# A change to a kernel

A Trainium2 kernel in raw Bass. Each change is traced through the code before it is run; then its result is given, and at the end why.

## The inputs

From the reference program:

~~~python
D_MODEL = 1024
BATCH = 1
SEQ = 256
DEPTH = 1
RMS_EPS = 1e-6
NEG_BIG = -1e30
TINY = 1e-20
HG_HEADS = 4
HG_DK = 128
HG_DV = 128
HG_CHUNK = 64
MOBA_HEADS = 4
MOBA_DH = 128
MOBA_BLOCK = 256
MOBA_TOPK = 3
MOBA_Q_CHUNK = 32
DSA_HEADS = 4
DSA_DH = 128
DSA_KV_RANK = 256
IDX_HEADS = 8
IDX_DIM = 64
DSA_TOPK_MAX = 256
DSA_Q_BLOCK = 128
REL_BUCKETS = 32
REL_MAX_DIST = 2048
N_BRANCH = 3
D_FF = ((8 * D_MODEL // 3 + 255) // 256) * 256
HG_W = HG_HEADS * HG_DV
MOBA_W = MOBA_HEADS * MOBA_DH
DSA_W = DSA_HEADS * DSA_DH
IN_SIZES = (HG_HEADS * HG_DK, HG_HEADS * HG_DK, HG_W, HG_W,
            MOBA_W, MOBA_W, MOBA_W,
            DSA_W, DSA_KV_RANK,
            IDX_HEADS * IDX_DIM, IDX_DIM, IDX_HEADS,
            N_BRANCH * D_MODEL)
IN_WIDTH = sum(IN_SIZES)
kernel_name = 'hybrid_hgrn2_moba_dsa_gated_block'
_drawn_inputs = setup_inputs
def setup_inputs(seed: int = 0) -> dict:
    key = jax.random.key(seed)
    ks = jax.random.split(key, 24)
    f32 = jnp.float32
    def nrm(k, shape, scale):
        return jax.random.normal(k, shape, f32) * scale
    def gain(k, shape):
        return 1.0 + 0.05 * jax.random.normal(k, shape, f32)
    return {
        'x': nrm(ks[0], (BATCH, SEQ, D_MODEL), 1.0),
        'w_in': nrm(ks[1], (DEPTH, D_MODEL, IN_WIDTH), D_MODEL ** -0.5),
        'pre_mix_norm': gain(ks[2], (DEPTH, D_MODEL)),
        'post_mix_norm': gain(ks[3], (DEPTH, D_MODEL)),
        'pre_ffn_norm': gain(ks[4], (DEPTH, D_MODEL)),
        'post_ffn_norm': gain(ks[5], (DEPTH, D_MODEL)),
        'hg_lb_logits': nrm(ks[6], (DEPTH, HG_HEADS * HG_DK), 0.5),
        'hg_norm_w': gain(ks[7], (DEPTH, HG_DV)),
        'dsa_kv_norm': gain(ks[8], (DEPTH, DSA_KV_RANK)),
        'dsa_w_uk': nrm(ks[9], (DEPTH, DSA_KV_RANK, DSA_HEADS, DSA_DH), DSA_KV_RANK ** -0.5),
        'dsa_w_uv': nrm(ks[10], (DEPTH, DSA_KV_RANK, DSA_HEADS, DSA_DH), DSA_KV_RANK ** -0.5),
        'idx_k_norm_w': gain(ks[11], (DEPTH, IDX_DIM)),
        'idx_k_norm_b': nrm(ks[12], (DEPTH, IDX_DIM), 0.02),
        'rel_bias': nrm(ks[13], (REL_BUCKETS, MOBA_HEADS + DSA_HEADS), 0.5),
        'w_branch_a': nrm(ks[14], (DEPTH, HG_W, D_MODEL), HG_W ** -0.5),
        'w_branch_b': nrm(ks[15], (DEPTH, MOBA_W, D_MODEL), MOBA_W ** -0.5),
        'w_branch_c': nrm(ks[16], (DEPTH, DSA_W, D_MODEL), DSA_W ** -0.5),
        'w_out': nrm(ks[17], (DEPTH, D_MODEL, D_MODEL), D_MODEL ** -0.5),
        'w_ffn_in': nrm(ks[18], (DEPTH, D_MODEL, 2 * D_FF), D_MODEL ** -0.5),
        'w_ffn_out': nrm(ks[19], (DEPTH, D_FF, D_MODEL), D_FF ** -0.5),
    }
def setup_inputs(seed=0):
    import zlib
    import numpy as np
    out = dict(_drawn_inputs(seed))
    spreads = {}
    factors = {'dsa_kv_norm': 2.813, 'hg_norm_w': 3.543}
    for name, (base, spread) in spreads.items():
        noise = np.random.default_rng([zlib.crc32(name.encode()), seed]).standard_normal(out[name].shape)
        drawn = base * np.exp(spread * noise) if base else spread * noise
        out[name] = __import__('jax').numpy.asarray(drawn.astype(out[name].dtype))
    for name, factor in factors.items():
        out[name] = (out[name] * factor).astype(out[name].dtype)
    return out
~~~

## The kernel

This version passes the check below. Parts that the changes do not touch are left out, as marked.

~~~python
from contextlib import ExitStack
import concourse.bass as bass
import numpy as np
from concourse import mybir
F32 = mybir.dt.float32
F32R = mybir.dt.float32r
U8 = mybir.dt.uint8
ALU = mybir.AluOpType
ACT = mybir.ActivationFunctionType
AX = mybir.AxisListType
P = 128
D = 1024
S = 256
TT = S // P
KT = D // P
H = 4
HW = H * P
NI, DI = 8, 64
RK = 256
RT = RK // P
DFF = 2816
FT = DFF // P
NKEEP = 64
EPS, NEG, TINY = 1e-6, -1e30, 1e-20
TAKEN = -3e38
SCALE = float(P) ** -0.5
ROOT = float(D) ** -0.5
BUCKETS, TW, SKEW = 32, 384, 16
C_HQ, C_HF, C_HI, C_HG, C_MQ, C_MK, C_MV, C_DQ, C_CKV, C_IW_END, C_G = (
    0, 512, 1024, 1536, 2048, 2560, 3072, 3584, 4096, 4936, 4936)
IN_BLOCKS = [("lat", C_CKV, 512), ("idx", C_CKV + 512, C_IW_END - C_CKV - 512), ("dq", C_DQ, 512),
             ("hf", C_HF, 512), ("hq", C_HQ, 512), ("hi", C_HI, 512), ("mq", C_MQ, 512), ("mk", C_MK, 512),
             ("mv", C_MV, 512), ("hg", C_HG, 512)]
# ... lines 34 to 41 stand in the diff
        blocks += [(f"gate{b}{c}", KT, 512) for b in BRANCHES]
        blocks += [(f"branch{b}{c}", H, 512) for b in BRANCHES]
    blocks += [(f"out{c}", KT, 512) for c in range(2)]
    blocks += [("fgu", KT, 512)]
    for j in range(CHUNKS):
        blocks += [(f"fg{j}", KT, 512), (f"fu{j}", KT, 512)]
    blocks += [(f"down{c}", FT, 512) for c in range(2)]
    blocks += [("uk", RT, HW), ("uv", RT, HW)]
    return blocks
BLOCKS = plan_blocks()
BLOCK = {n: b for b, (n, _, _) in enumerate(BLOCKS)}
def plan_units():
    units = []
    for b, (name, n, w) in enumerate(BLOCKS):
        if name == "lat":
            units += [(b + c, kt + k, (w, IN_BLOCKS[1][2])[c]) for kt in (0, n // 2) for c in range(2) for k in range(0, n // 2, 2)]
        elif name == "out0":
            units += [(b + c, kt + k, w) for kt in (0, n // 2) for c in range(2) for k in range(0, n // 2, 2)]
        elif name not in ("idx", "out1"):
            units += [(b, kt, w) for kt in range(0, n, 2)]
        if name == "dq":
            units += [(BLOCK["uk"], 0, HW), (BLOCK["uv"], 0, HW)]
    return units[:-2]
UNITS = plan_units()
OFFSETS = [int(v) for v in np.cumsum([0] + [P * 2 * w for _, _, w in UNITS])]
LAST_UNIT = {BLOCKS[b][0]: u for u, (b, _, _) in enumerate(UNITS)}
FIRST_UNIT = {BLOCKS[b][0]: u for u, (b, _, _) in reversed(list(enumerate(UNITS)))}
NOT_LAST = list(int(v) for v in np.cumsum([kt + 2 != BLOCKS[b][1] for b, kt, _ in UNITS]))
RING, SPLIT = 10, 6
EARLY = 2
BIAS_STORE, BIAS_LOAD = 14, 18
LEVELS = [1, 2, 4, 8, 16, 32, 64]
STRIP = 32
NSTRIP = P // STRIP
IN_STRIP = [w for w in LEVELS if 2 * w <= STRIP]
HALF_STRIP = STRIP // 2
# ... lines 78 to 96 left out
    edges = [0] + [m for m in range(1, S) if bucket[m] != bucket[m - 1]] + [S]
    return [(int(bucket[a]), a, z) for a, z in zip(edges, edges[1:])]
SPREAD = bias_spread()
def constants():
    eye = np.eye(P, dtype=np.float32)
    j, i = np.arange(P)[:, None] % STRIP, np.arange(STRIP)[None, :]
    masks = [((i // (2 * w)) == (j // (2 * w)))[:, np.arange(STRIP) // w % 2 == 1] & ((j // w) % 2 == 0) for w in IN_STRIP]
    strips = np.concatenate(masks + [i == j], axis=1).astype(np.float32)
    hot = np.zeros((BUCKETS + 1, TW), np.float32)
    bucket = bias_runs()
    for m in range(TW):
        dist = S - 1 - m
        hot[bucket[dist] if dist >= 0 else BUCKETS, m] = 1.0
    return eye, np.ascontiguousarray(strips), hot
COLS = {"pre_mix": (0, 8), "lb": (8, 12), "kv_norm": (12, 14), "ik_w": (14, 15), "ik_b": (15, 16)}
NCOLS = 16
def build_block(nc, w_stream, x_in, cols_in, eye_in, levels_in, hot_in, rel_in,
                hg_norm, post_mix, pre_ffn, post_ffn, out):
    ctx = ExitStack()
    with ctx:
        def sb(name, shape, dt=F32, stack=ctx):
# ... lines 118 to 128 stand in the diff
        cols = sb("cols", [P, NCOLS])
        st = sb("st", [P, 160])
        post = sb("post", [P, D])
# ... lines 132 to 138 stand in the diff
        x0 = sb("x0", [P, TT, D], stack=early)
        stage = sb("stage", [P, 3, TT, 512], stack=early)
# ... lines 141 to 147 stand in the diff
        hqT = sb("hqT", [P, H, S], stack=early)
        iqT = hqT
        kT = sb("kT", [P, H, S], stack=early)
        pre = sb("pre", [P, H, S], stack=early)
        qp = sb("qp", [P, H, S], stack=early)
        near = sb("near", [P, H * TT, STRIP], stack=early)
        tri = sb("tri", [P, H, TW], stack=early)
        qT = sb("qT", [P, H, S], stack=early)
        kcT = sb("kcT", [P, H, S], stack=early)
        vc = sb("vc", [P, TT, HW], stack=early)
        mv = sb("mv", [P, TT, HW], stack=early)
        hv = x0[:, 0].rearrange("p (t n) -> p t n", t=TT)
        gw = x0[:, 1].rearrange("p (t n) -> p t n", t=TT)
        bias = sb("bias", [P, 2 * H, S], stack=early)
        prob = sb("prob", [P, H * TW], stack=early)
        probT = sb("probT", [P, H * TW], stack=early)
        rel = sb("rel", [2 * H, BUCKETS], stack=early)
        relu = tmp
        score = sb("score", [P, TW], stack=early)
        work = sb("work", [P, TW], stack=early)
        rel8 = score[0:2 * H]
        top8 = sb("top8", [P, 2, 8], stack=early)
        strips = sb("strips", [P, N_MASKS + STRIP], stack=early)
        lvl = sb("lvl", [P, N_MASKS], U8, stack=early)
        hgn = sb("hgn", [P, P], stack=early)
        early.close()
# ... lines 174 to 198 left out
        raw_loaded = [sem(f"raw_loaded{i}") for i in range(RING)]
        half_loaded = [[sem(f"half_loaded{u}{k}") for k in range(2)] for u in range(EARLY)]
        half_high, half_low = ([[sem(f"half_{n}{u}{k}") for k in range(2)] for u in range(EARLY)] for n in ("high", "low"))
        warm_set, hT_low, first_high, first_low = sem("warm_set"), [sem(f"hT_low{t}") for t in range(TT)], sem("first_high"), sem("first_low")
        high_done, low_done, unit_used = sem("high_done"), sem("low_done"), sem("unit_used")
# ... lines 204 to 211 left out
        tri_zeroed, tri_near = sem("tri_zeroed"), sem("tri_near")
# ... lines 213 to 246 left out
        def wait_unit_used(eng, u):
            b, kt, _ = UNITS[u]
            name, n_kt, _ = BLOCKS[b]
            if kt + 2 == n_kt:
                if name in ("uk", "uv"):
                    wait_job(eng, "kc1" if name == "uk" else "vc1")
# ... lines 253 to 268 left out
        tri3 = tri[:]
        prob3 = prob[:].rearrange("p (h k) -> p h k", h=H)
        probT3 = probT[:].rearrange("p (h k) -> p h k", h=H)
        lvl3 = lvl[:].rearrange("p (l k) -> p l k", l=len(IN_STRIP))
        tri4 = tri[:].rearrange("p h (a k) -> p h a k", k=P)
        def half_kt(ap, t, j):
            return ap[:, 4 * j:4 * j + 4, t * P:(t + 1) * P]
        def token_strip(ap, r, k0=0, n=H):
            v = ap[:, k0:k0 + n, :].rearrange("p k (m c) -> p (k m) c", c=STRIP)
            return v.rearrange("p (m q) c -> p m q c", q=NSTRIP)[:, :, r, :]
        def strip_bank(ps, m=H * TT):
            return ps[:, 0:m * STRIP].rearrange("p (m c) -> p m c", c=STRIP)
        def heads(ap, n=H):
            return ap.rearrange("p (h k) -> p h k", h=n)
        def pair(ap):
            return ap.rearrange("p (k s) -> p k s", k=2)
        def f_tiles(ap, j, t):
            return ap[:, 4 * j + 2 * t:4 * j + 2 * t + 2, :]
        def inp(t, j):
            return tmp[:, j] if t == 0 else probT[:, 512 * j:512 * (j + 1)]
        def final_pieces(t):
            edges = (0, 512, D) if t == 0 else (0, 512, 768, D)
            return [slice(a, z) for a, z in zip(edges, edges[1:])]
        def store_piece(eng, t, k):
            y_rows = out.rearrange("o (t p) d -> p (o t) d", p=P)
# ... lines 294 to 305 stand in the diff
            if k == 3:
                after_job(eng, f"hT{t}0")
            else:
                eng.wait_ge(first_low, 2 * k + t + 1)
        def first_bank(t, k):
            return bank[job_bank(f"hT{t}0")[0]][:, k * P:(k + 1) * P]
        block = ctx.enter_context(nc.Block())
        @block.sync
        def _(sp):
            x_rows = x_in.rearrange("o (t p) d -> p (o t) d", p=P)
            def x_half(t, c):
                sl = slice(c * 512, (c + 1) * 512)
                sp.dma_start(x0[:, t, sl], x_rows[:, t, sl]).then_inc(x_loaded[t][c], 16)
# ... lines 319 to 325 stand in the diff
                for k in range(2):
                    load_half(u, k)
            for u, (b, kt, w) in enumerate(UNITS):
                if u < EARLY:
                    continue
# ... lines 331 to 337 stand in the diff
                    sp.dma_start(rel[:], rel_in.rearrange("b h -> h b"), allow_slow_non_contiguous=True).then_inc(rel_loaded, 16)
                if u == BIAS_STORE:
                    sp.wait_ge(rel_spread, len(SPREAD) + 1)
                    rows = rel8.rearrange("h (o m) -> h o m", o=1).to_broadcast([2 * H, SKEW, TW])
                    sp.dma_start(scratch.rearrange("(h p m) -> h p m", h=2 * H, p=SKEW), rows).then_inc(rel_stored, 16)
                if BIAS_LOAD <= u < BIAS_LOAD + P // SKEW:
                    if u == BIAS_LOAD:
                        sp.wait_ge(rel_stored, 16)
                    q = (u - BIAS_LOAD) * SKEW
                    skewed = bass.AP(scratch.tensor, P - 1 - q, [[TW - 1, SKEW], [SKEW * TW, 2 * H], [1, S]])
                    sp.dma_start(bias[q:q + SKEW], skewed).then_inc(bias_loaded, 16)
                if u == FIRST_UNIT["branch11"] - 1:
                    sp.wait_ge(s["merged"], 4)
                    sp.dma_start(x1[:], x_rows).then_inc(x1_loaded, 16)
                    sp.dma_start(wf, pre_ffn.to_broadcast([P, D])).then_inc(x1_loaded, 16)
                if u == LAST_UNIT["down0"]:
                    sp.wait_ge(s["x1_ready"], TT)
                    sp.dma_start(post[:], post_ffn.to_broadcast([P, D])).then_inc(post_loaded, 16)
            store_piece(sp, 0, 0)
            store_piece(sp, 0, 1)
            store_piece(sp, 1, 0)
            store_piece(sp, 1, 2)
            sp.wait_ge(s["stored"], 16 * 5)
        @block.scalar
        def _(act):
            last = [None]
            n_steps = [0]
            next_unit = [0]
            def did(ins, semaphore=None, value=None):
                if semaphore is None:
                    n_steps[0] += 1
                    semaphore, value = act_step, n_steps[0]
                ins.then_inc(semaphore, 1)
                last[0] = (semaphore, value)
            def settle():
                act.wait_ge(*last[0])
            def high_until(u_end):
                while next_unit[0] <= min(u_end, len(UNITS) - 1):
                    u = next_unit[0]
# ... lines 377 to 383 stand in the diff
            did(act.activation(stat(ZERO), stat(HALF), ACT.Exp))
            def input_high(n, t, j):
                after_job(act, f"hT{t}{j}")
                did(act.activation(half_kt(hTh, t, j), heads(inp(t, j)), ACT.Copy), s["hT_high"], n)
            def high_half(u, k):
                u, sl = half_unit(u, k)
                act.wait_ge(half_loaded[u][k], 16)
                did(act.activation(wh[:, u, sl], raw[:, u, sl], ACT.Copy), half_high[u][k], 1)
            def high_first(t, k):
                if (t, k) == (0, 0):
                    act.wait_ge(cols_loaded, 16)
                if k:
                    wait_first_low(act, t, k - 1)
                else:
                    wait_job(act, f"hT{t}0")
                did(act.activation(first_kt(hTh, t, k), first_bank(t, k), ACT.Copy, scale=cols[:, k:k + 1]), first_high, 2 * k + t + 1)
            high_first(0, 0)
            high_first(1, 0)
            high_first(0, 1)
            high_first(1, 1)
            high_half(0, 1)
# ... lines 405 to 410 left out
            next_unit[0] = EARLY
# ... lines 412 to 431 left out
            def stage_copy(name, slot, w, src_units):
                high_until(src_units)
                act.wait_ge(s["x_rstd"], 1)
                for t in range(TT):
                    ps = wait_block(act, name, t)
                    did(act.activation(stage[:, slot, t, 0:w], ps[:, 0:w], ACT.Copy, scale=stat(X_RS + t)), *block_read(name, t))
# ... lines 438 to 442 left out
            def copy_jobs(jobs, dst):
                for i, name in enumerate(jobs):
                    ps = wait_job(act, name)
                    did(act.activation(dst(i), ps[:, 0:512], ACT.Copy), *job_read(name))
            def flat(ap, i):
                return ap[:, 2 * i:2 * i + 2, :].rearrange("p h t -> p (h t)")
            def copy_block(name, dst):
                for i in range(2):
                    ps = wait_block(act, name, i)
                    did(act.activation(flat(dst, i), ps[:, 0:512], ACT.Copy), *block_read(name, i))
            high_until(12)
            after_job(act, "ckvT")
            did(act.activation(ckvh, ckvT[:], ACT.Copy), s["ckv_high"], 1)
# ... lines 456 to 460 left out
            did(act.activation(row1[:], ps[:, 0:S], ACT.Copy), *job_read("row1"))
# ... lines 462 to 479 left out
            for h in range(H):
                did(act.activation(kT[:, h], kT[:, h], ACT.Copy, scale=stat(OML + h)))
# ... lines 482 to 496 left out
            def probT_copy(kind):
                v = probT[:].rearrange("p (m q c) -> p m q c", q=NSTRIP, c=STRIP)
                for r in range(NSTRIP):
                    ps = wait_job(act, f"{kind}P{r}")
                    did(act.activation(v[:, :, r, :], strip_bank(ps, TW // STRIP), ACT.Copy), *job_read(f"{kind}P{r}"))
            def y_high(jobs, b, k):
                for i, name in enumerate(jobs):
                    ps = wait_job(act, name)
                    did(act.activation(flat(yh[b], i), ps[:, 0:512], ACT.Copy), s["y_high"], 2 * k + i + 1)
            def tokens(name, dst, units):
                high_until(units)
                for t in range(TT):
                    ps = wait_block(act, name, t)
                    did(act.activation(dst[:, t, :], ps[:, 0:512], ACT.Copy, scale=stat(X_RS + t)), *block_read(name, t))
            def normalise(k):
                act.wait_ge(sums_inverted, k + 1)
                for t in range(TT):
                    for h in range(H):
                        row = prob3[:, h, 0:P] if t == 0 else prob3[:, h, P:TW]
                        ins = act.activation(row, row, ACT.Copy, scale=stat(RCP + 8 * k + t * H + h))
# ... lines 517 to 520 left out
            def spread_near():
                act.wait_ge(tri_zeroed, 1)
                after_job(act, "L16")
                for n in range(NSTRIP):
                    sl = slice(n * STRIP, (n + 1) * STRIP)
                    did(act.activation(tri4[sl, :, 0:3:2, sl], near[sl].rearrange("p (h t) k -> p h t k", t=TT), ACT.Copy), tri_near, n + 1)
# ... lines 527 to 563 left out
            for r in range(NSTRIP):
                ps = wait_job(act, f"yaT{r}")
                did(act.activation(token_strip(yh[0], r), strip_bank(ps), ACT.Copy), s["y_high"], 5 + r)
# ... lines 567 to 569 left out
            def m_high(c):
                for t in range(TT):
                    act.wait_ge(s["merged"], 4 * c + TT + t + 1)
                    did(act.activation(f_tiles(mTh, c, t), pair(merged2[:, c, t]), ACT.Copy), s["mT_high"], TT * c + t + 1)
# ... lines 574 to 583 left out
            def h2_high(t):
                for j in range(2):
                    ps = wait_job(act, f"h2T{t}{j}")
                    did(act.activation(half_kt(hTh, t, j), heads(ps[:]), ACT.Copy), s["h2_high"], 2 * t + j + 1)
# ... lines 588 to 610 left out
            def f_high(j):
                for t in range(TT):
                    act.wait_ge(*block_read(f"fu{j}", t))
                    did(act.activation(f_tiles(fT_h, j, t), pair(fa[:, j % 2, t]), ACT.Copy), s["fT_high"], 2 * j + t + 1)
            for j in range(CHUNKS):
                high_until(LAST_UNIT[f"fg{j}"] + 5)
                silu(j)
                if j == 0:
                    ps = wait_job(act, "fT")
                    did(act.activation(f_tiles(fT_h, CHUNKS, 0), pair(ps[:, 0:512]), ACT.Copy), s["fgu_high"], 1)
# ... lines 621 to 624 left out
                for t in range(TT):
                    ps = wait_block(act, f"down{c}", t)
                    settle()
                    did(act.activation(tmp[:, t], ps[:, 0:512], ACT.Square, scale=ROOT, accum_out=stat(DN_P + 2 * t + c)),
                        s["down_squares"], 2 * c + t + 1)
            store_piece(act, 1, 1)
        @block.vector
        def _(dve):
            last = [None]
            n_steps = [0]
            next_unit = [0]
            def did(ins, semaphore=None, value=None):
                if semaphore is None:
                    n_steps[0] += 1
                    semaphore, value = dve_step, n_steps[0]
                ins.then_inc(semaphore, 1)
                last[0] = (semaphore, value)
            def settle():
                if last[0] is not None:
                    dve.wait_ge(*last[0])
            def low_until(u_end):
# ... lines 646 to 653 stand in the diff
            did(dve.memset(qp[:, 0], 1.0), warm_set, 1)
            def scale_input(t, j):
                ps = wait_job(dve, f"hT{t}{j}")
                w4 = cols[:, 4 * j:4 * j + 4].rearrange("p (k o) -> p k o", o=1).to_broadcast([P, 4, P])
                did(dve.tensor_tensor(heads(inp(t, j)), heads(ps[:]), w4, ALU.mult), *job_read(f"hT{t}{j}"))
            def low_half(u, k):
                u, sl = half_unit(u, k)
                dve.wait_ge(half_high[u][k], 1)
                did(dve.tensor_tensor(wl[:, u, sl], raw[:, u, sl], wh[:, u, sl].bitcast(F32), ALU.subtract), half_low[u][k], 1)
            def low_first(t, k):
                dve.wait_ge(first_high, 2 * k + t + 1)
                ins = dve.scalar_tensor_tensor(out=first_kt(hTl, t, k), in0=first_bank(t, k), scalar=cols[:, k:k + 1],
                                               in1=first_kt(hTh, t, k).bitcast(F32), op0=ALU.mult, op1=ALU.subtract)
                if k == 3:
                    did(ins, *job_read(f"hT{t}0"))
# ... lines 669 to 675 stand in the diff
            low_half(0, 0)
            low_first(0, 1)
            low_first(1, 1)
            low_half(0, 1)
            low_first(0, 2)
            low_first(1, 2)
            low_half(1, 0)
            low_first(0, 3)
            low_first(1, 3)
            next_unit[0] = EARLY
            low_until(2)
            scale_input(0, 1)
            low_until(4)
            scale_input(1, 1)
            low_until(5)
            dve.wait_ge(s["hT_high"], 2)
            did(dve.tensor_tensor(half_kt(hTl, 1, 1), heads(inp(1, 1)), half_kt(hTh, 1, 1).bitcast(F32), ALU.subtract), hT_low[1], 1)
            a, b_ = COLS["lb"]
            did(dve.tensor_tensor(stat(ONE, H), cols[:, a:b_], cols[:, a:b_], ALU.subtract), s["lb_delta"], 1)
            low_until(6)
            dve.wait_ge(s["x_squares"], 4)
# ... lines 697 to 704 left out
            did(dve.tensor_tensor(stat(LB, H), stat(OML, H), stat(OML, H), ALU.subtract))
# ... lines 706 to 725 left out
            did(dve.tensor_tensor(ckvl, ckvT[:], ckvh.bitcast(F32), ALU.subtract), s["ckv_low"], 1)
# ... lines 727 to 783 left out
            def level(i):
                w = LEVELS[i]
                ps = wait_job(dve, f"L{w}")
                if w in IN_STRIP:
# ... lines 788 to 791 left out
                    src = ps[:, 0:H * TT * HALF_STRIP].rearrange("p (c g k) -> p c g k", c=H * TT, k=w)
                    did(dve.copy_predicated(upper, mask, src), *job_read(f"L{w}"))
                    return
                if w == STRIP:
                    dve.wait_ge(tri_zeroed, 1)
                for j in range(0, P, 2 * w):
                    src = ps[j:j + w, 0:H * TT * w].rearrange("p (h t k) -> p h t k", h=H, t=TT)
                    ins = dve.tensor_copy(tri4[j:j + w, :, 0:3:2, j + w:j + 2 * w], src)
# ... lines 800 to 803 left out
            for r in range(NKEEP // 8):
                src = score if r == 0 else work
                for t, (a, z) in enumerate(((0, P), (P, TW))):
                    if r:
                        settle()
                    did(dve.max(top8[:, t], src[:, a:z]))
                    settle()
                    did(dve.match_replace(work[:, a:z], top8[:, t], src[:, a:z], TAKEN))
# ... lines 812 to 825 left out
            def logits(pre_, k, head0):
                for i in range(3):
                    ps = wait_job(dve, f"{pre_}l{i}")
                    if i == 0:
                        bs = bias[:, head0:head0 + H, P:S]
                        dst = prob3[:, :, 0:P]
                        src = heads(ps[:])
                    else:
# ... lines 834 to 836 left out
                        src = heads(ps[:], 2)
                    did(dve.scalar_tensor_tensor(out=dst, in0=src, scalar=stat(Q_SCALE + min(i, 1)), in1=bs, op0=ALU.mult, op1=ALU.add), *job_read(f"{pre_}l{i}"))
# ... lines 839 to 857 left out
            def y_low(jobs, b, k):
                for i, name in enumerate(jobs):
                    ps = wait_job(dve, name)
                    dve.wait_ge(s["y_high"], 2 * k + i + 1)
                    did(dve.tensor_tensor(flat(yl[b], i), ps[:, 0:512], flat(yh[b], i).bitcast(F32), ALU.subtract), *job_read(name))
# ... lines 863 to 920 left out
            for r in range(NSTRIP):
                ps = wait_job(dve, f"yaT{r}")
                dve.wait_ge(s["y_high"], 5 + r)
                did(dve.tensor_tensor(token_strip(yl[0], r), strip_bank(ps), token_strip(yh[0], r).bitcast(F32), ALU.subtract), *job_read(f"yaT{r}"))
# ... lines 925 to 948 left out
            def m_low(c):
                for t in range(TT):
                    dve.wait_ge(s["mT_high"], TT * c + t + 1)
                    did(dve.tensor_tensor(f_tiles(mTl, c, t), pair(merged2[:, c, t]), f_tiles(mTh, c, t).bitcast(F32), ALU.subtract), s["mT_low"], TT * c + t + 1)
# ... lines 953 to 963 left out
            def weigh(t, c):
                sl = slice(c * 512, (c + 1) * 512)
                ps = wait_block(dve, f"out{c}", t)
                dve.wait_ge(s["out_squares"], 2 * t + c + 1)
                did(dve.tensor_tensor(mow[:, t, sl], ps[:], pw[:, sl], ALU.mult))
                if c == 0:
                    did(dve.tensor_tensor(mo[:, t, sl], ps[:], post[:, sl], ALU.mult), *block_read(f"out{c}", t))
            def second_input(t):
# ... lines 972 to 977 left out
                for c in range(2):
                    sl = slice(c * 512, (c + 1) * 512)
                    did(dve.scalar_tensor_tensor(out=h2[:, t, sl], in0=mow[:, t, sl], scalar=stat(OUT_RS + t), in1=h2[:, t, sl],
                                                 op0=ALU.mult, op1=ALU.add), s["h2_input"], 2 * t + c + 1)
            def h2_low(t):
                for j in range(2):
                    ps = wait_job(dve, f"h2T{t}{j}")
                    dve.wait_ge(s["h2_high"], 2 * t + j + 1)
                    did(dve.tensor_tensor(half_kt(hTl, t, j), heads(ps[:]), half_kt(hTh, t, j).bitcast(F32), ALU.subtract),
# ... lines 987 to 1024 left out
            def f_low(j):
                for t in range(TT):
                    dve.wait_ge(s["fT_high"], 2 * j + t + 1)
                    did(dve.tensor_tensor(f_tiles(fT_l, j, t), pair(fa[:, j % 2, t]), f_tiles(fT_h, j, t).bitcast(F32), ALU.subtract),
                        s["fT_low"], 2 * j + t + 1)
            for j in range(CHUNKS):
# ... lines 1031 to 1035 left out
                if j == 0:
# ... lines 1037 to 1039 left out
                    did(dve.tensor_tensor(f_tiles(fT_l, CHUNKS, 0), pair(ps[:, 0:512]), f_tiles(fT_h, CHUNKS, 0).bitcast(F32), ALU.subtract),
# ... lines 1041 to 1045 left out
            low_until(len(UNITS))
            dve.wait_ge(post_loaded, 32)
            for c in range(2):
                for t in range(TT):
                    sl = slice(c * 512, (c + 1) * 512)
# ... lines 1051 to 1059 left out
                    did(dve.tensor_tensor(mo[:, t, sl], ps[:], post[:, sl], ALU.mult))
# ... lines 1061 to 1067 left out
        def _(pool):
            last = [None]
            n_steps = [0]
            def did(ins, semaphore=None, value=None):
                if semaphore is None:
                    n_steps[0] += 1
                    semaphore, value = pool_step, n_steps[0]
                ins.then_inc(semaphore, 1)
                last[0] = (semaphore, value)
            def settle():
                pool.wait_ge(*last[0])
            did(pool.memset(stat(HALF, 8), -0.5), half_set, 1)
            did(pool.memset(eye[:], 1.0))
            settle()
            did(pool.affine_select(out=eye[:], in_=eye[:], compare_op=ALU.is_ge, fill=0.0, base=0, pattern=[[-1, P]], channel_multiplier=1))
            settle()
            did(pool.affine_select(out=eye[:], in_=eye[:], compare_op=ALU.is_ge, fill=0.0, base=0, pattern=[[1, P]], channel_multiplier=-1), eye_made, 1)
            u, sl = half_unit(1, 1)
            pool.wait_ge(half_high[1][1], 1)
            did(pool.tensor_tensor(wl[:, u, sl], raw[:, u, sl], wh[:, u, sl].bitcast(F32), ALU.subtract), half_low[1][1], 1)
            pool.wait_ge(s["hT_high"], 1)
            did(pool.tensor_tensor(half_kt(hTl, 0, 1), heads(inp(0, 1)), half_kt(hTh, 0, 1).bitcast(F32), ALU.subtract), hT_low[0], 1)
            did(pool.memset(rel8[:, S:TW], NEG), rel_spread, 1)
# ... lines 1091 to 1097 stand in the diff
                settle()
# ... lines 1099 to 1104 stand in the diff
            rstd(IK_RS, IK_SS, 2, DI, s["ik_rstd"])
            for t in range(TT):
                pool.wait_ge(s["relu_used"], 2 if t == 0 else 6)
                diag = score[:, 0:P] if t == 0 else score[:, 2 * P:TW]
                did(pool.affine_select(out=diag, in_=diag, compare_op=ALU.is_ge, fill=NEG, base=0,
                                       pattern=[[-1, P]], channel_multiplier=1), s["score_ready"], t + 1)
            pool.wait_ge(s["gates_ready"], 1)
            after_block(pool, "hq")
            def halves(ap, w):
                v = ap.rearrange("p h t -> p (h t)").rearrange("p (g two s) -> p g two s", two=2, s=w)
                return v[:, :, 0, :], v[:, :, 1, :]
            did(pool.tensor_tensor(qp[:], hqT[:], pre[:], ALU.mult), s["level_built"], 1)
            for i, w in enumerate(LEVELS):
                g = H * S // (2 * w)
                k_lo, _ = halves(kT[:], w)
                _, q_up = halves(qp[:], w)
                f_lo, f_up = (f[:, :, w - 1:w] for f in halves(pre[:], w))
                wait_job(pool, f"L{w}")
                settle()
                did(pool.tensor_tensor(k_lo, k_lo, f_up.to_broadcast([P, g, w]), ALU.mult))
                did(pool.tensor_tensor(q_up, q_up, f_lo.to_broadcast([P, g, w]), ALU.mult), s["level_built"], i + 2)
# ... lines 1126 to 1130 left out
            def root(dst, src, done, value):
                did(pool.tensor_tensor(stat(dst), stat(src), stat(HALF), ALU.pow), done, value)
# ... lines 1133 to 1142 left out
        def _(pe):
# ... lines 1144 to 1147 left out
                next_job[0] += 1
                b, n = job_bank(name)
                if n:
                    pe.wait_ge(bank_read[b], n)
                return bank[b]
            def end(name, ins):
                ins.then_inc(bank_full[job_bank(name)[0]], 1)
            def lhs_of(name):
                if name.startswith("branch"):
                    b = int(name[6])
                    return yh[b], yl[b]
                if name.startswith("out"):
                    return mTh, mTl
                if name.startswith("down"):
                    return fT_h, fT_l
                return hTh, hTl
            def wait_weights(u):
                pe.wait_ge(low_done, u + 1 - EARLY)
            def products(u, t, ks=(0, 1)):
                b, kt0, w = UNITS[u]
                name, n_kt, _ = BLOCKS[b]
# ... lines 1169 to 1176 stand in the diff
                for k in ks:
                    kt = kt0 + k
                    if name in BY_FEATURE:
                        for i in range(2):
                            h = 2 * t + i
                            for w_, x_ in ((rh, high), (rl, high), (rh, low)):
                                first = kt == i == 0 and w_ is rh and x_ is high
                                final = kt == n_kt - 1 and x_ is low
                                ins = pe.matmul(bank[bk][:, i * S:(i + 1) * S], w_[:, k, h * P:(h + 1) * P], x_[:, kt, :], start=first, stop=final,
                                                skip_group_check=True)
                        continue
                    for lhs, rhs in ((high, rh), (high, rl), (low, rh)):
                        first = kt == 0 and lhs is high and rhs is rh
                        final = kt == n_kt - 1 and lhs is low
                        ins = pe.matmul(bank[bk][:, 0:w], lhs[:, kt, t * P:(t + 1) * P], rhs[:, k], start=first, stop=final)
                if ks[-1] == 0:
                    return
                if kt0 + 2 == n_kt:
                    ins.then_inc(bank_full[bk], 1)
                elif t == TT - 1:
                    ins.then_inc(unit_used, 1)
# ... lines 1198 to 1207 left out
            def transposes(name, sources):
                ps = begin(name)
                for i, src in enumerate(sources):
                    ins = pe.transpose(ps[:, i * P:(i + 1) * P], src, eye[:])
                end(name, ins)
            def strip_transposes(names, sources):
                banks = [begin(n) for n in names]
                for m, src in enumerate(sources):
                    for r, ps in enumerate(banks):
                        rows = slice(r * STRIP, (r + 1) * STRIP)
                        ins = pe.transpose(ps[:, m * STRIP:(m + 1) * STRIP], src[rows], eye[rows, rows])
# ... lines 1219 to 1222 left out
            def all_tiles(src, h0=0):
                return [src[:, t, (h0 + k) * P:(h0 + k + 1) * P] for k in range(4) for t in range(TT)]
            def tiles(src, h0=None):
                return [src[:, t, (h0 + k) * P:(h0 + k + 1) * P] for k in range(2) for t in range(TT)]
# ... lines 1227 to 1232 left out
            def early_products(k):
                b, _, w = UNITS[0]
                u, sl = half_unit(k // 2, k % 2)
                high, low = wh[:, u, sl], wl[:, u, sl]
                pe.wait_ge(half_high[u][k % 2], 1)
                banks = [bank[block_bank(BLOCKS[b][0], t)[0]][:, 0:w] for t in range(TT)]
                for t in range(TT):
                    at = slice(t * P, (t + 1) * P)
                    pe.wait_ge(first_high, 2 * k + t + 1)
                    pe.matmul(banks[t], hTh[:, k, at], high, start=k == 0, stop=False)
                    wait_first_low(pe, t, k)
                    pe.matmul(banks[t], hTl[:, k, at], high, start=False, stop=False)
# ... lines 1245 to 1258 left out
            next_unit[0] = EARLY
# ... lines 1260 to 1265 left out
            products(5, 0)
            pe.wait_ge(hT_low[1], 1)
            products(4, 1)
            products(5, 1)
            next_unit[0] = 6
            units(9)
            pe.wait_ge(s["ckv_ready"], 2)
            transposes("ckvT", [stage[:, 0, t, k * P:(k + 1) * P] for k in range(RT) for t in range(TT)])
            transposes("iqT0", tiles(stage[:, 0], 2))
            units(10)
            after_block(pe, "idx")
            transposes("iqT1", tiles(stage[:, 1], 0))
            pe.wait_ge(s["row1_diag"], TT)
            ps = begin("row1")
            end("row1", pe.matmul(ps[:, 0:S], qp[:, 0, 0:P], diag1, start=True, stop=True))
            units(11)
            pe.wait_ge(s["ckv_low"], 1)
            u = next_unit[0]
            wait_weights(u)
            for i in range(2):
                ps = begin(f"kc{i}")
                for k in range(2):
# ... lines 1288 to 1294 stand in the diff
            u += 1
            wait_weights(u)
            for t in range(TT):
# ... lines 1298 to 1304 stand in the diff
            pe.wait_ge(s["ik_ready"], 4)
            transposes("ikT", [ikn[:, t] for t in range(TT)])
            units(14)
            after_job(pe, "iqT1")
            after_job(pe, "ikT")
            for i in range(0, 6, 2):
                units(15 if i < 4 else 17)
                pair = [begin(f"ix{i}"), begin(f"ix{i + 1}")]
                t, n = INDEXER[i][0], len(INDEXER[i][1])
                w = 512 // n
                for k in range(n):
                    for ps, (_, its_heads) in zip(pair, INDEXER[i:i + 2]):
                        h = its_heads[k]
                        b = DI * (h % 2)
                        ins = pe.matmul(ps[:, k * w:(k + 1) * w], iqT[b:b + DI, h // 2, t * P:(t + 1) * P], ikT[b:b + DI, 0:w], start=True, stop=True)
                        if k == n - 1:
                            end(f"ix{i + h % 2}", ins)
            units(18)
            units(20)
            def logits(kind):
                for i in range(3):
                    ps = begin(f"{kind}l{i}")
# ... lines 1327 to 1347 left out
            for c, h, t in tokens_of:
                for j in range(0, P, STRIP):
                    at = slice(t * P + j, t * P + j + STRIP)
                    ins = pe.matmul(ps[j:j + STRIP, c * STRIP:(c + 1) * STRIP], kT[:, h, at], hqT[:, h, at], start=True, stop=True)
            end("diag", ins)
            def level(i):
# ... lines 1354 to 1356 left out
                for c, h, t in tokens_of:
                    if w in IN_STRIP:
                        for j in range(0, P, STRIP):
                            at = slice(t * P + j, t * P + j + STRIP)
                            upper = qp[:, h, at].rearrange("p (g two k) -> p g two k", two=2, k=w)[:, :, 1, :]
                            ins = pe.matmul(ps[j:j + STRIP, c * HALF_STRIP:(c + 1) * HALF_STRIP], kT[:, h, at], upper, start=True, stop=True)
# ... lines 1363 to 1407 left out
            for t in range(TT):
                ps = begin(f"ho{t}")
                for h in range(H):
                    hs = slice(h * P, (h + 1) * P)
# ... lines 1412 to 1473 left out
            units(LAST_UNIT["down1"] - SPLIT)
            units_by_tile(LAST_UNIT["down1"])
def weight_stream(w_in, w_uk, w_uv, w_branch, w_out, w_ffn_in, w_ffn_out):
    start = {n: c for n, c, _ in IN_BLOCKS}
    parts = []
    for b, kt, w in UNITS:
        name = BLOCKS[b][0]
# ... lines 1481 to 1488 left out
        elif name in ("uk", "uv"):
            pieces = [(w_uk if name == "uk" else w_uv, 0, HW)]
# ... lines 1491 to 1498 left out
        rows = slice(kt * P, (kt + 2) * P)
        unit = np.concatenate([m[rows, c:c + n] for m, c, n in pieces], axis=1)
        parts.append(unit.reshape(2, P, w).transpose(1, 0, 2).reshape(-1))
    return np.concatenate(parts)
def kernel(x, w_in, pre_mix_norm, post_mix_norm, pre_ffn_norm, post_ffn_norm, hg_lb_logits, hg_norm_w, dsa_kv_norm,
# ... lines 1504 to 1514 left out
    arrays = {
        "w_stream": weight_stream(w_in, np.asarray(dsa_w_uk).reshape(RK, HW), np.asarray(dsa_w_uv).reshape(RK, HW), w_branch, w_out, w_ffn_in, w_ffn_out),
# ... lines 1517 to 1533 left out
~~~

## The check

Each version is built for the chip and then run in the instruction-level simulator with its race detector on. The run must end, and the outputs must be finite and agree with the reference within bounds. A version can fail by a data race, a semaphore race, a deadlock, NaN or inf, wrong values, a read of memory that it has not written, or a refusal by the build. The simulator fills memory that was never written with NaN and refuses most reads of bytes that still belong to an earlier tile.

## Change 1, to the kernel above

~~~diff
--- before.py
+++ after.py
@@ -34,8 +34,8 @@
 BRANCHES = (1, 2, 0)
 CHUNKS = DFF // 512
 BY_FEATURE = ("dq", "hf", "hq", "mq", "mk") + tuple(f"{n}{b}{c}" for n in ("gate", "branch") for b in BRANCHES for c in range(2)) + tuple(f"f{c}{j}" for c in "gu" for j in range(CHUNKS))
-SHIFTED = BY_FEATURE + ("uk",)
-SHIFTS, PLACE = (48, 16), 1024 + 64
+APART = BY_FEATURE + ("uk",)
+START, PLACE = 16, 1024 + 64
 def plan_blocks():
     blocks = [(n, KT, w) for n, _, w in IN_BLOCKS]
     for c in range(2):
@@ -118,11 +118,13 @@
             return stack.enter_context(nc.sbuf_tensor(name, shape, dt))
         def sem(name):
             return ctx.enter_context(nc.semaphore(name))
+        skip = [sb("skip2", [P, 3 * START])]
         ring = ExitStack()
         raw = sb("raw", [P, RING, PLACE], stack=ring)
         ring.close()
         wl = sb("wl", [P, RING, PLACE], F32R)
         wh = sb("wh", [P, SPLIT, PLACE], F32R)
+        skip.append(sb("skip3", [P, START]))
         hTh = sb("hTh", [P, KT, S], F32R)
         hTl = sb("hTl", [P, KT, S], F32R)
         eye = sb("eye", [P, P])
@@ -132,7 +134,7 @@
         tmp = sb("tmp", [P, 2, 512])
         sig = sb("sig", [P, 3, TT, 512])
         row1 = sb("row1", [P, S])
-        skip = [sb("skip0", [P, 16])]
+        skip.append(sb("skip0", [P, START]))
         yh = [sb(f"yh{b}", [P, H, S], F32R) for b in range(3)]
         yl = [sb(f"yl{b}", [P, H, S], F32R) for b in range(3)]
         early = ExitStack()
@@ -141,7 +143,7 @@
         ikn = sb("ikn", [P, TT, P], stack=early)
         ikc = sb("ikc", [P, TT, DI], stack=early)
         iws = sb("iws", [P, TT, NI], stack=early)
-        skip.append(sb("skip1", [P, 16], stack=early))
+        skip.append(sb("skip1", [P, START], stack=early))
         ckvT = sb("ckvT", [P, RT, S], stack=early)
         ikT = sb("ikT", [P, S], stack=early)
         ckvh, ckvl = yh[0][:, 0:RT], yl[0][:, 0:RT]
@@ -294,12 +296,17 @@
             sl = final_pieces(t)[k]
             eng.wait_ge(s["final_ready"], 2 * t + k + 1)
             eng.dma_start(y_rows[:, t, sl], mo[:, t, sl]).then_inc(s["stored"], 16)
-        def place(u):
-            name = BLOCKS[UNITS[u][0]][0]
-            a = SHIFTS[u % 2] if name in SHIFTED else 0
-            return slice(a, a + 2 * UNITS[u][2])
+        def halves_of(ring, i, u):
+            w = UNITS[u][2]
+            if BLOCKS[UNITS[u][0]][0] in APART:
+                return ring[:, i].rearrange("p (k n) -> p k n", k=2)[:, :, 0:w]
+            return ring[:, i, START:START + 2 * w].rearrange("p (k n) -> p k n", k=2)
+        def place(ring, i, u):
+            if BLOCKS[UNITS[u][0]][0] in APART:
+                return halves_of(ring, i, u)
+            return ring[:, i, START:START + 2 * UNITS[u][2]]
         def half_unit(u, k):
-            return u, slice(k * 512, (k + 1) * 512)
+            return u, slice(START + k * 512, START + (k + 1) * 512)
         def first_kt(ap, t, k):
             return ap[:, k, t * P:(t + 1) * P]
         def wait_first_low(eng, t, k):
@@ -319,7 +326,7 @@
             def load_half(u, k):
                 src = w_stream[OFFSETS[u]:OFFSETS[u + 1]].rearrange("(p n) -> p n", p=P)
                 _, sl = half_unit(u, k)
-                sp.dma_start(raw[:, u, sl], src[:, sl]).then_inc(half_loaded[u][k], 16)
+                sp.dma_start(raw[:, u, sl], src[:, k * 512:(k + 1) * 512]).then_inc(half_loaded[u][k], 16)
             x_half(0, 0)
             x_half(1, 0)
             for u in range(EARLY):
@@ -331,7 +338,9 @@
                 if u >= RING:
                     wait_unit_used(sp, u - RING)
                 src = w_stream[OFFSETS[u]:OFFSETS[u + 1]].rearrange("(p n) -> p n", p=P)
-                sp.dma_start(raw[:, u % RING, place(u)], src).then_inc(raw_loaded[u % RING], 16)
+                if BLOCKS[b][0] in APART:
+                    src = src.rearrange("p (k n) -> p k n", k=2)
+                sp.dma_start(place(raw, u % RING, u), src).then_inc(raw_loaded[u % RING], 16)
                 if u in (2, 3):
                     x_half(u - 2, 1)
                 if u == 5:
@@ -377,7 +386,7 @@
                     act.wait_ge(raw_loaded[u % RING], 16 * (u // RING + (u % RING >= EARLY)))
                     if u >= SPLIT:
                         wait_unit_used(act, u - SPLIT)
-                    did(act.activation(wh[:, u % SPLIT, place(u)], raw[:, u % RING, place(u)], ACT.Copy), high_done, u + 1 - EARLY)
+                    did(act.activation(place(wh, u % SPLIT, u), place(raw, u % RING, u), ACT.Copy), high_done, u + 1 - EARLY)
                     next_unit[0] += 1
             act.dma_start(cols[:], cols_in).then_inc(cols_loaded, 16)
             act.wait_ge(half_set, 1)
@@ -646,8 +655,7 @@
                 while next_unit[0] <= min(u_end, len(UNITS) - 1):
                     u = next_unit[0]
                     dve.wait_ge(high_done, u + 1 - EARLY)
-                    did(dve.tensor_tensor(wl[:, u % RING, place(u)], raw[:, u % RING, place(u)],
-                                          wh[:, u % SPLIT, place(u)].bitcast(F32), ALU.subtract), low_done, u + 1 - EARLY)
+                    did(dve.tensor_tensor(place(wl, u % RING, u), place(raw, u % RING, u), place(wh, u % SPLIT, u).bitcast(F32), ALU.subtract), low_done, u + 1 - EARLY)
                     next_unit[0] += 1
             def flat(ap, i):
                 return ap[:, 2 * i:2 * i + 2, :].rearrange("p h t -> p (h t)")
@@ -669,7 +677,7 @@
                 else:
                     did(ins, first_low, 2 * k + t + 1)
             dve.wait_ge(half_loaded[0][0], 16)
-            did(dve.tensor_copy(wh[:, 0, 0:512], raw[:, 0, 0:512]), half_high[0][0], 1)
+            did(dve.tensor_copy(wh[:, 0, START:START + 512], raw[:, 0, START:START + 512]), half_high[0][0], 1)
             dve.wait_ge(cols_loaded, 16)
             low_first(0, 0)
             low_first(1, 0)
@@ -1091,7 +1099,6 @@
             pool.wait_ge(rel_loaded, 16)
             for n, (b, a, z) in enumerate(SPREAD):
                 did(pool.tensor_copy(rel8[:, a:z], rel[:, b:b + 1].to_broadcast([2 * H, z - a])), rel_spread, n + 2)
-            did(pool.memset(tri[:], 0.0), tri_zeroed, 1)
             def rstd(dst, src, n, count, done, value=1):
                 settle()
                 did(pool.tensor_scalar(stat(RMS_TMP, n), stat(src, n), 1.0 / count, EPS, ALU.mult, ALU.add))
@@ -1099,6 +1106,7 @@
                 did(pool.tensor_tensor(stat(dst, n), stat(RMS_TMP, n), stat(HALF, n), ALU.pow), done, value)
             pool.wait_ge(s["out_sums"], 1)
             rstd(X_RS, X_SS, 2, D, s["x_rstd"])
+            did(pool.memset(tri[:], 0.0), tri_zeroed, 1)
             pool.wait_ge(s["lat_squares"], 2)
             rstd(LAT_RS, LAT_SS, 2, RK, s["lat_rstd"])
             pool.wait_ge(s["ik_squares"], 1)
@@ -1169,8 +1177,8 @@
                 high, low = lhs_of(name)
                 if (t, ks[0]) == (0, 0):
                     wait_weights(u)
-                rh = wh[:, u % SPLIT, place(u)].rearrange("p (k n) -> p k n", k=2)
-                rl = wl[:, u % RING, place(u)].rearrange("p (k n) -> p k n", k=2)
+                rh = halves_of(wh, u % SPLIT, u)
+                rl = halves_of(wl, u % RING, u)
                 bk, n = block_bank(name, t)
                 if kt0 == ks[0] == 0 and n:
                     pe.wait_ge(bank_read[bk], n)
@@ -1288,7 +1296,7 @@
                     h = 2 * i + k
                     for r in range(RT):
                         for w_, c_ in ((wh, ckvh), (wl, ckvh), (wh, ckvl)):
-                            at = SHIFTS[u % 2] + r * HW + h * P
+                            at = r * (PLACE // 2) + h * P
                             ins = pe.matmul(ps[:, k * S:(k + 1) * S], w_[:, u % (SPLIT if w_ is wh else RING), at:at + P], c_[:, r, :],
                                             start=r == 0 and w_ is wh and c_ is ckvh, stop=r == RT - 1 and c_ is ckvl)
                 end(f"kc{i}", ins)
@@ -1298,7 +1306,7 @@
                 ps = begin(f"vc{t}")
                 for r in range(RT):
                     for c_, w_ in ((ckvh, wh), (ckvh, wl), (ckvl, wh)):
-                        ins = pe.matmul(ps[:], c_[:, r, t * P:(t + 1) * P], w_[:, u % (SPLIT if w_ is wh else RING), r * HW:(r + 1) * HW],
+                        ins = pe.matmul(ps[:], c_[:, r, t * P:(t + 1) * P], w_[:, u % (SPLIT if w_ is wh else RING), START + r * HW:START + (r + 1) * HW],
                                         start=r == 0 and w_ is wh and c_ is ckvh, stop=r == RT - 1 and c_ is ckvl)
                 end(f"vc{t}", ins)
             next_unit[0] = u + 1
~~~

### Trace

1. The hunks, in order.
- Constants: `SHIFTED`/`SHIFTS` become `APART`/`START = 16`; `PLACE` stays 1088.
- Allocation: `skip2` (48 floats) goes before `raw`, `skip3` (16 floats) after `wh`; `skip0` becomes an append and `skip1` keeps its size.
- Helpers: `place(u)` becomes `halves_of(ring, i, u)` and `place(ring, i, u)`; `half_unit` is offset by `START`.
- SP: `load_half` has its own source columns; the unit load uses a split source for `APART`.
- ACT and DVE: the high and low splits use the new views; the DVE copy into `wh[:, 0]` moves to `START`.
- Pool: the memset of `tri` moves behind `rstd(X_RS, ...)`.
- PE: `rh`, `rl` and the `kc`/`vc` columns change.

2. Names and the allocation order. `skip = [sb("skip2", ...)]` is bound before `skip.append(sb("skip3", ...))`, and `skip0` and `skip1` append later. `raw` is opened on `ring`, `ring.close()` follows, then `wl` has the same shape. Does `skip2` separate the `raw` and `wl` addresses? It is on `ctx`, ahead of both, so both start 192 bytes later and still coincide. `early` and whatever follows its close share one base, moved by 256 bytes in all, so their mutual overlap is unchanged.

3. Space. The printed persistent tensors come to 43520 (`wl`) + 26112 (`wh`) + 16384 (`hTh`, `hTl`) + 512 + 64 + 640 + 4096 + 4096 + 12288 + 1024 + 64 + 24576 = 133376 bytes. The early set, from `x0` to `hgn`, adds 89936 with 5 masks of 16 columns. That is 223312 before the change and 223568 after. The Trainium skill gives 229376 active bytes per partition and about 208 KiB once the descriptor scratch is taken off. The kernel that passes already stands above the latter, so that reserve cannot be binding in full here. Against 229376, 5808 bytes remain. The tensors opened after `early.close()` are left out, so the total for the later phase cannot be formed; growth is 256 bytes.

4. Placement bounds. For `APART`, `ring[:, i]` has 1088 columns, cut into 2 × 544 and trimmed to w = 512: columns 0..511 and 544..1055. For the rest, 16..16+2w; at w = 512 the end is 1040, and for `idx` w = 4936 − 4608 = 328, so the end is 672. All lie within 1088. Is any `APART` unit of another width? `dq`, `hf`, `hq`, `mq`, `mk`, the gates, branches and `fg`/`fu` are all 512, and `uk` is `HW` = 512. `fgu` is not among the `f{c}{j}` names, so it is flat for writer and reader alike.

5. Early units 0 and 1. `UNITS` begins `(lat,0)`, `(lat,2)`, `(idx,0)`, `(idx,2)`, so both are flat at 512. `half_unit(u, 0)` is 16..527 and `half_unit(u, 1)` is 528..1039. If the source used the same slice, it would overrun 1024 stream columns; `load_half` now takes `src[:, k * 512:(k + 1) * 512]`, so 0..511 and 512..1023. The DVE copy writes `wh[:, 0, 16:528]`, which matches what `early_products(0)` reads. `high_half`, `low_half` and Pool's (1,1) subtraction all call `half_unit`. The remainder of the early product lines is left out, but the printed `high, low` come from the same slice.

6. A flat unit, u = 2 (`idx`). SP writes `raw[:, 2, 16:672]`; ACT waits `raw_loaded[2]` ≥ 16 × (0 + 1) = 16 and writes `wh[:, 2, 16:672]`; DVE subtracts into `wl[:, 2, 16:672]`; PE's `halves_of` views that range as 2 × 328. Every byte read was written.

7. An `APART` unit. Its source has 1024 columns per partition, viewed as (2, 512), matching the destination (2, 512). `weight_stream` stores `reshape(2, P, w).transpose(1, 0, 2)`, so the first half is k = 0. ACT and DVE take three-dimensional views of equal shape; neither touches gap columns 512..543. The `.bitcast(F32)` keeps the element size and is applied to strided views elsewhere, such as `half_kt(...)`. PE uses `w_[:, k, h * P:(h + 1) * P]`, whose partitions remain dim 0.

8. `uk` and `uv`. `kc` reads `r * 544 + h * 128`: for r = 1, h = 3 columns 928..1055, the tail of the second half. `uv` is not in `APART`; `vc` reads 16 + r × 512, giving 16..527 and 528..1039, its flat range. Both agree with the writers.

9. Ring reuse with changing placement. Could a later DMA with a different range overwrite bytes still read? Unit 10 waits `wait_unit_used(sp, 0)`, and ACT's write of unit u waits for u − 6. These waits concern whole slots, not columns, so the changed ranges need no extra wait. The semaphore counts are untouched.

10. The moved memset, as producer. Of its later writers, `spread_near` and the `STRIP` level wait `tri_zeroed` ≥ 1 themselves. Does something needed for `out_sums` wait on `tri_zeroed`? The printed waits on it occur after the `L16` and `L32` jobs, while `x_rstd` already gates `stage_copy`, so no cycle appears. No printed early line uses `tri`.

11. The moved memset, as neighbour. `rstd(X_RS)` now settles on the last `rel_spread` value; it depends on nothing in `tri`. `rstd(LAT_RS)` overwrites `RMS_TMP`, which the X power instruction reads. Its `settle()` used to wait `x_rstd`; now `last` is `(tri_zeroed, 1)`. Is the power instruction then unordered? The Trainium skill states strict FIFO per Q7 core, each core serving its own 16 partitions, and completion only after all eight. A finished 128-partition memset therefore puts every core past the power instruction. The level loop likewise signals only `q_up` after `k_lo`. The hazard is ordered.

12. Weighing. Every view pairs with its writer, the changed slices stay in bounds, and no wait was lost. The riskiest new access is Pool's rewrite of `RMS_TMP` behind the memset, closed by the `settle()` on `tri_zeroed` with in-order cores. Remaining doubt lies in the unseen later allocation against 256 extra bytes. The forecast is a pass.

Verdict before the run: it passes the check (chance of passing: 88 in 100).

### Result

The version passed the check. It also gave the right result on a Trainium2 chip.

## Why change 1 passed

A near version read memory that it had not written, or went out of bounds:

~~~text
RuntimeError: Attempt to read data for sbuf tensor raw (id: 7) accessed memory that's partially uninitialized
~~~

From that version to this one:

~~~diff
--- before.py
+++ after.py
@@ -678,5 +678,5 @@
                     did(ins, first_low, 2 * k + t + 1)
             dve.wait_ge(half_loaded[0][0], 16)
-            did(dve.tensor_copy(wh[:, 0, 0:512], raw[:, 0, 0:512]), half_high[0][0], 1)
+            did(dve.tensor_copy(wh[:, 0, START:START + 512], raw[:, 0, START:START + 512]), half_high[0][0], 1)
             dve.wait_ge(cols_loaded, 16)
             low_first(0, 0)
~~~

The most exposed spot is the lone early split that does not use `half_unit`. SP's `load_half(0, 0)` writes `raw[:, 0, sl]`, and `sl` is now 16..527. DVE waits `half_loaded[0][0]` and copies with literal columns, so the shift must be repeated by hand: `did(dve.tensor_copy(wh[:, 0, START:START + 512], raw[:, 0, START:START + 512]), half_high[0][0], 1)`. Reader and writer then agree, and `wh` receives the 16..527 that `early_products(0)` reads. The source slice `src[:, k * 512:(k + 1) * 512]` keeps the stream columns at 0..1023.

The near version kept `0:512` on both sides. By the code, columns 0..15 of slot 0 have no writer before this copy, and 16..511 do. That fits the message's "partially uninitialized" read of `raw`; the message does not name the instruction, but the run-to-run diff changes only this line. Had it continued (not run), `wh` columns 512..527 would have missed this copy, although PE multiplies by them.

The rule comes from the check's statement and the message: a read such as this copy's must cover only written bytes. It is the code that shows which bytes those are.

The trace in hindsight. The forecast was right, and step 5 decided it by pairing the DVE copy's 16..527 with the load and the PE read.

Step 11 is false in "signals only `q_up` after `k_lo`": `k_lo` goes through `did` and increments `pool_step` too; the next `settle()` merely waits on `q_up`'s `level_built`.

The totals 133376, 89936, 223568 and 5808 recount correctly. Step 3 left the later allocation open, and steps 5, 9 and 10 touch left-out lines; the build and the run settle the space doubt, and the chip also gave the right result.

To carry over. When a buffer's data is moved by an offset inside a helper, look for accesses that spell the old columns literally, and compare each one's range with what the shifted load writes.
